# A change to a kernel

A Trainium2 kernel in raw Bass. Each change is traced through the code before it is run; then its result is given, and at the end why.

## The inputs

From the reference program:

~~~python
D_MODEL = 1024
BATCH = 1
SEQ = 256
DEPTH = 2
HEAD_DIM = 64
MIX_WIDTH = D_MODEL
N_HEADS_A = (MIX_WIDTH // 2) // (2 * HEAD_DIM)
DV_A = 2 * HEAD_DIM
N_HEADS_B = (MIX_WIDTH // 2) // HEAD_DIM
DILATED_PATTERNS = ((128, 1), (512, 4), (2048, 16))
N_HEADS_C = (MIX_WIDTH // 2) // HEAD_DIM
MOBA_BLOCK = 256
MOBA_TOPK = 3
MOBA_Q_CHUNK = 16
N_HEADS_D = (MIX_WIDTH // 2) // HEAD_DIM
FORGET_BIAS_INIT = 4.0
Q_BLOCK = 128
NUM_BUCKETS = 32
MAX_DISTANCE = 128
N_BIAS_HEADS = max(N_HEADS_A + N_HEADS_B, N_HEADS_C)
D_FF = -(-8 * D_MODEL // (3 * 256)) * 256
LN_EPS = 1e-5
DEEPNORM_ALPHA = (2 * DEPTH) ** 0.25
DEEPNORM_BETA = (8 * DEPTH) ** -0.25
ATTN_SCALE = HEAD_DIM ** -0.5
AB_SIZES = [N_HEADS_A * 2 * HEAD_DIM, N_HEADS_A * 2 * HEAD_DIM, N_HEADS_A * DV_A,
            N_HEADS_B * HEAD_DIM, N_HEADS_B * HEAD_DIM, N_HEADS_B * HEAD_DIM]
CD_SIZES = [N_HEADS_C * HEAD_DIM] * 3 + [N_HEADS_D * HEAD_DIM] * 3 + [N_HEADS_D]
IN_AB = sum(AB_SIZES)
NA_KH = 8
def setup_inputs(seed=0):
    out = dict(first_inputs(seed))
    for name, value in second_inputs(seed + 1).items():
        if name != "x":
            out[name + "_2"] = value
    return out
def setup_inputs(seed=0):
    import zlib
    import numpy as np
    out = dict(_drawn_inputs(seed))
    spreads = {}
    factors = {'b_ada': 3.955,
     'diff_subln_g': 8.0,
     'forget_b': 32.056,
     'b_ada_2': 2.797,
     'norm_g_2': 8.0,
     'qk_norm_g_2': 8.0,
     'na_rpb_2': 8.0,
     'wa_sink_2': 8.0}
    for name, (base, spread) in spreads.items():
        noise = np.random.default_rng([zlib.crc32(name.encode()), seed]).standard_normal(out[name].shape)
        drawn = base * np.exp(spread * noise) if base else spread * noise
        out[name] = jnp.asarray(drawn.astype(out[name].dtype))
    for name, factor in factors.items():
        out[name] = (out[name] * factor).astype(out[name].dtype)
    return out
~~~

## The kernel

This version passes the check below. Parts that the changes do not touch are left out, as marked.

~~~python
from contextlib import ExitStack
import numpy as np
import concourse.bass as bass
from concourse import mybir
F32 = mybir.dt.float32
F32R = mybir.dt.float32r
ALU = mybir.AluOpType
ACT = mybir.ActivationFunctionType
AX = mybir.AxisListType
P = 128
D = 1024
NT = D // P
T = 256
DFF = 2816
NF = DFF // P
DEPTH = 2
HD = 64
CW = 256
KC = 8
# ... lines 20 to 30 left out
AW = 512
AK = KC * CW // AW
AG = KC // AK
# ... lines 34 to 45 left out
    for kv in range(2):
# ... lines 47 to 83 left out
    def __init__(self, sem, credit=0):
        self.sem, self.total, self.credit = sem, credit, credit
    def take(self, n):
        at = self.total
        self.total += n
        return at
class At:
    def __init__(self, reg, u, unroll, n):
        self.reg, self.u, self.unroll, self.n = reg, u, unroll, n
    def __call__(self, f):
        first = f(self.u)
        if self.reg is None:
            return first
        steps = [f(self.u + self.unroll * k) for k in range(self.n)]
        by = steps[1] - steps[0]
        assert all(b - a == by for a, b in zip(steps, steps[1:])), steps
        return self.reg * by + first if by else first
def each(eng, lo, hi, unroll, body, chain=None, links=0):
    for s in range(lo, hi):
        body(At(None, s, 1, 1))
class Chain:
    def __init__(self, eng, sem):
        self.eng, self.sem, self.k, self.reg, self.per = eng, sem, 0, None, 0
# ... lines 107 to 111 left out
    def mark(self, ins):
        self.k += 1
        ins.then_inc(self.sem, 1)
        return self.k
    def wait(self, k):
        self.eng.wait_ge(self.sem, self.reg * self.per + k if self.reg is not None else k)
    def link(self, ins):
        self.wait(self.mark(ins))
# ... lines 120 to 122 left out
        self.k0, self.kt, self.c0, self.cw, self.order = k0, kt, c0, cw, order
        self.pieces = []
class Piece:
    def __init__(self, g, chunk, k0, kt):
        self.g, self.chunk, self.k0, self.kt = g, chunk, k0, kt
class Stage:
    def __init__(self, kind, *, ada=None, bias=None, bias_in=None, chunks=None, diff=None,
                 first=None, gain=None, gain_b=None, gate=None, groups=None, h_wait=None, half=None, hidden=None,
                 hi=None, host=None, items=None, koff=None, ktile=None, last_ln=None, layer=None, hosted=None,
                 mm=None, n=None, name=None, nblk=None, need=None, normed=None, o_wait=None, out=None, pairs=None,
# ... lines 133 to 135 left out
        self.kind, self.ada, self.bias, self.bias_in = kind, ada, bias, bias_in
        self.chunks, self.diff, self.first, self.gain, self.gain_b = chunks, diff, first, gain, gain_b
        self.gate, self.groups, self.h_wait, self.half, self.hidden = gate, groups, h_wait, half, hidden
        self.hi, self.host, self.items, self.koff, self.ktile = hi, host, items, koff, ktile
        self.last_ln, self.layer, self.hosted, self.mm, self.n = last_ln, layer, hosted, mm, n
        self.name, self.nblk, self.need, self.normed, self.o_wait, self.out = name, nblk, need, normed, o_wait, out
        self.pairs, self.q_in, self.qoff, self.qtile, self.ready = pairs, q_in, qoff, qtile, ready
        self.rmm, self.ro, self.root, self.rows, self.sums, self.scale = rmm, ro, root, rows, sums, scale
        self.shift, self.silu, self.sink, self.sq, self.steps = shift, silu, sink, sq, steps
        self.take, self.unroll, self.vblk, self.vcol, self.vrow = take, unroll, vblk, vcol, vrow
# ... lines 146 to 152 left out
        self.what, self.chunk, self.grp, self.host, self.n = what, chunk, grp, host, n
class Rows:
    def __init__(self, chunks, host, grp):
        self.chunks, self.host, self.grp = chunks, host, grp
# ... lines 157 to 160 left out
        self.bias, self.sink, self.diff, self.out = bias, sink, diff, out
# ... lines 162 to 165 left out
        self.g, self.u, self.host, self.gg, self.ug = g, u, host, gg, ug
# ... lines 167 to 170 left out
def _build(nc, ctx, a, c, out):
    def sem(name):
        return ctx.enter_context(nc.semaphore(name))
    def sb(name, shape, dt=F32):
        return ctx.enter_context(nc.sbuf_tensor(name, shape, dt))
    X = sb("X", [P, NT, 2 * T])
# ... lines 177 to 181 left out
    T1 = sb("tmp1", [P, 2, 2 * T])
    T2 = sb("tmp2", [P, 2, 2 * T])
    RB = sb("rstd", [P, 2 * T])
    ident = sb("ident", [P, P])
# ... lines 186 to 192 stand in the diff
    G_COLS = sb("gain_cols", [P, 112])
# ... lines 194 to 200 stand in the diff
    FB = sb("forget_bias", [8, 1])
    NSINK = sb("neg_sink", [P, 16])
    MX = sb("min_part", [P, 4])
    NM = sb("neg_max", [P, 4])
# ... lines 205 to 243 left out
    LROW = region("lambda_rows", [P, 4, HD])
# ... lines 245 to 255 left out
    BANK = [ctx.enter_context(nc.psum_tensor(f"bank{b}", [P, 512], F32)) for b in range(8)]
    PAIR = [(BANK[0], BANK[1]), (BANK[2], BANK[3])]
    B_T, B_STAT, B_ADA = (BANK[4], BANK[5]), BANK[6], BANK[7]
# ... lines 259 to 261 left out
    na_dram = nc.dram_tensor("na_skew", (64, NA_LINE), F32, kind="Internal").ap()
    landed = [sem(f"chunk_landed{i}") for i in range(RAW)]
# ... lines 264 to 270 stand in the diff
    tokens_in = sem("tokens_in")
    TURN_BANKS = (3, 4, 5, 6, 1, 0, 3, 4)
    setup_act, t5_rows, region_free = sem("x_turned"), sem("t5_rows_ready"), sem("lambda_done")
    skew_out, skew_src, na_out = sem("skew_out"), sem("skew_src"), sem("na_out")
    silu_done, cols_done = sem("silu_done"), sem("cols_done")
# ... lines 276 to 300 left out
    CHUNKS, PIECES, GROUPS, ADA = [], [], [], []
# ... lines 302 to 305 left out
    def chunk(kind, w, k0, kt, c0, cw=CW, order=None):
        ch = Chunk(len(CHUNKS), kind, w, k0, kt, c0, cw, order)
# ... lines 308 to 324 left out
    def vectors(ch):
        m, at = ch.order
        return 1 if m < 2 or (m == 3 and at * AW >= 5 * D) else 2
    def ada_chunk():
        m, k = ada_at["m"], ada_at["c"]
        ch = chunk("a", view(W["ada"][m]), AK * (k % AG), AK, AW * (k // AG), AW, order=(m, k // AG))
# ... lines 331 to 337 left out
    def add(kind, **k):
# ... lines 339 to 348 left out
    def mod(kind, ada, shift, scale, n, gain=None, gain_b=None, last_ln=False):
# ... lines 350 to 362 left out
    def ffn(w_in, w_out, n, ada, gate, half, hosted, first):
        steps, host = [], hosted
# ... lines 365 to 372 left out
        for m in range(4):
            cs = [chunk("g", view(w_out), k, min(KC, NF - k), CW * m) for k in range(0, NF, KC)]
            groups.append(Rows(chunks=cs, host=ada_chunk() if host and m < 3 else None,
                               grp=group("dve")))
# ... lines 377 to 379 left out
    def w_out(w, n, ada, gate, first, hosted):
        groups = [Rows(chunks=[chunk("g", view(w), 0, KC, CW * m)], host=ada_chunk() if m < hosted else None,
                       grp=group("dve")) for m in range(4)]
        add("proj", n=n, groups=groups, ada=ada, gate=gate, half=False, hidden=False, first=first,
            ready=o_done.total, x_out=x_ready.take(1),
            need=need(ada, gate))
    def qkv(w, items, n, hosted, q_n, layer):
        st = add("qkv", n=n, items=[], ready=h_ready.total, first=n == T, layer=layer)
        for c0, what in items:
            if what[0] == "forget":
                st.items.append(Item(what=what, chunk=chunk("f", view(w), 0, KC, c0, 8), grp=None, host=None, n=n))
            else:
                ch = chunk("g", view(w), 0, KC, c0)
                host = ada_chunk() if len(st.items) < hosted else None
                st.items.append(Item(what=what, chunk=ch, grp=group("act"), host=host,
# ... lines 395 to 400 stand in the diff
        return [Half(n=0, p=p, qt=qt, nb=nblk(qt), q=qtile(p), k=ktile(p), qoff=qoff, koff=koff, vblk=vblk,
                     vcol=vcol(p), vw=vw, vrow=vrow, bias=bias and (lambda hh, p=p, qt=qt: bias(p, hh, qt)),
                     sink=None if sink is None else sink(p), diff=diff, out=out(p))
# ... lines 404 to 420 left out
        at = 0
# ... lines 422 to 424 left out
    def causal_heads(q, k, vcol, out_tile, bias, diff=False):
        return heads(lambda p: q + p, lambda p: k + p, lambda p: vcol + P * p, lambda p: out_tile + p, bias,
                     diff=diff, nblk=lambda qt: qt + 1, vrow=D)
    def t5(h0):
        def bias(p, hh, qt):
            at = T * h0(p, hh) + (P if qt == 0 else 0)
            return BT[:, at:at + P * (qt + 1)]
        return bias
    add("setup")
    ada_run(8)
    mod("mod", 0, 0, 1, T)
# ... lines 436 to 442 stand in the diff
    w_out(a["w_o"][0], T, 0, 2, True, 4)
    mod("ln", 0, 3, 4, T, gain=0, gain_b=32)
    ffn(a["w_ffn_in"][0], a["w_ffn_out"][0], T, 0, 5, False, True, True)
    mod("ln", 1, 0, 1, T, gain=8, gain_b=40)
# ... lines 447 to 453 stand in the diff
    FORGET = PLAN[-1].halves[8:]
    w_out(a["w_o"][1], T, 1, 2, True, 3)
# ... lines 456 to 458 left out
    for l in range(DEPTH):
        last = l == DEPTH - 1
        n = 2 * T
        mod("rms", 2 + l, 0, 1, n, gain=64 + 24 * l)
        ffn(a["w_ffn_up_2"][l, 0], a["w_ffn_down_2"][l, 0], n, 2 + l, 2, True, True, False)
# ... lines 464 to 470 stand in the diff
            root=qn_root.take(1), out=qn_out.take(13), rmm=rope_mm.take(7), ro=rope_out.take(7),
            q_in=state["q_in"], bias_in=bias_in.total)
# ... lines 473 to 477 left out
        if not last:
            one = dict(nblk=lambda qt: 2, qoff=T, koff=T, vblk=2, bias=None)
            halves += heads(lambda p: p, lambda p: p, lambda p: P * p, lambda p: p, **one)
            halves += heads(lambda p: 4 + p, lambda p: 5 + p // 2, lambda p: 512 + HD * (p // 2), lambda p: 4 + p,
# ... lines 482 to 488 stand in the diff
    assert len(ADA) == sum(ADA_CHUNKS), len(ADA)
    def raw_ap(n, kt, cw):
        return RAWS[:, n % RAW, 0:kt * cw].rearrange("p (t n) -> p t n", t=kt)
    def wait_landed(eng, at, f):
        eng.wait_ge(landed[f(at.u).n % RAW], at(lambda s: 16 * (f(s).n // RAW + 1)))
# ... lines 494 to 497 left out
        ch = p.chunk
# ... lines 499 to 511 left out
    def wait_slot(eng, at, f):
        if f(at.u).n < RAW:
            return
        before = lambda s: CHUNKS[f(s).n - RAW]
        if before(at.u).kind == "g":
            wait_split(eng, at, lambda s: before(s).pieces[-2])
            if at.reg is not None:
                eng.sem_inc(sp_waited, 1)
            wait_split(eng, at, lambda s: before(s).pieces[-1])
        else:
            eng.wait_ge(ada_used if before(at.u).kind == "a" else forget_used,
                        at(lambda s: before(s).raw_order + 1))
        if at.reg is not None:
            eng.sem_inc(sp_waited, 1)
    def unroll(s):
        return 4 if s.host else 2
    act_waited, pool_waited, sp_waited = sem("act_waited"), sem("pool_waited"), sem("sp_waited")
    def wait_apart(eng, on, value, count):
        eng.wait_ge(on, value)
        eng.sem_inc(count, 1)
    block = ctx.enter_context(nc.Block())
    @block.sync
    def _(sp):
        def load(at, f):
# ... lines 536 to 538 left out
            sp.dma_start(raw_ap(ch.n, ch.kt, ch.cw), src).then_inc(landed[ch.n % RAW], 16)
        def load_one(ch):
            load(At(None, 0, 1, 1), lambda s: ch)
        def ffn_in(s):
            def step(at):
                load(at, lambda k: s.steps[k].g)
                if s.host:
                    load(at, lambda k: s.steps[k].host)
                load(at, lambda k: s.steps[k].u)
# ... lines 548 to 551 left out
        def bias(s, part, parts):
# ... lines 553 to 579 left out
        for s, after in zip(PLAN, PLAN[1:] + [None]):
# ... lines 581 to 602 left out
    def _(pool):
        chain = Chain(pool, pool_chain)
        def const(dst, src):
            pool.dma_start(dst, src).then_inc(const_in, 16)
        def setup():
            for t in credited:
                pool.sem_inc(t.sem, t.credit)
# ... lines 610 to 628 left out
            pool.dma_start(t5_dram.rearrange("r n l -> n r l"),
                           T5ROW[:, None, :].broadcast_to([N_T5, T5_COPIES, BIAS_L])).then_inc(skew_out, 16)
# ... lines 631 to 640 left out
        def ffn_in(s):
            def step(at):
                t = at(lambda k: 2 * k)
                pool.wait_ge(act_hi.sem, at(lambda k: s.hi + k + 1))
                pool.tensor_tensor(AL[:, bass.ds(t, 2), 0:s.n], T2[:, :, 0:s.n],
                                   AH[:, bass.ds(t, 2), 0:s.n].bitcast(F32), ALU.subtract
                                   ).then_inc(act_ready.sem, 1)
            each(pool, 0, 10, unroll(s), step)
            step(At(None, 10, 1, 1))
        for s in PLAN:
# ... lines 651 to 658 left out
            elif s.kind == "attn":
                if s.sub:
                    pool.wait_ge(skew_out, 48)
                    pool.dma_start(na_dram, na_lines.rearrange("h w -> (h w)").rearrange("(o n) -> o n", o=1)
# ... lines 663 to 691 stand in the diff
                before = lambda s: GROUPS[f(s).n - 2]
                pe.wait_ge(before(at.u).tally.sem, at(lambda s: before(s).done))
        def features(at, f, grp, kt_all, k_base, xh, xl, n, width=2, left=None, ready=None):
            ch = f(at.u)
            for i, pc in enumerate(ch.pieces):
                wait_split(pe, at, lambda s: f(s).pieces[i])
                wh = WH[:, pc.g % SPLIT, :].rearrange("p (t n) -> p t n", n=CW)
                wl = WL[:, pc.g % SPLIT, :].rearrange("p (t n) -> p t n", n=CW)
                for k in range(pc.kt):
# ... lines 701 to 703 left out
                    for j in range(width):
                        ins = product(PAIR[grp.n % 2][j][:, 0:n], kk, wh[:, k, j * P:(j + 1) * P],
                                      wl[:, k, j * P:(j + 1) * P], xh[:, kk, 0:n], xl[:, kk, 0:n],
                                      kk == 0, kk == kt_all - 1)
# ... lines 708 to 713 stand in the diff
                    o = bank_of(tt)[:, at_col(tt):at_col(tt) + cw]
                    first = kk == 0 and at_col(tt) == 0
                    h, lo = HH[:, kk, tt * P:(tt + 1) * P], HL[:, kk, tt * P:(tt + 1) * P]
                    mm(o, h, wh[:, k, col:col + cw], first, False)
# ... lines 718 to 721 left out
        def modulated(last):
            return lambda kk: pe.wait_ge(h_ready.sem, last - NT + kk + 1)
        def qkv(s):
            for it in s.items:
                ch, grp = it.chunk, it.grp
                ready = modulated(s.ready) if it is s.items[0] else None
                if it.what[0] == "forget":
                    wait_landed(pe, one, lambda _: ch)
# ... lines 730 to 735 left out
                wait_bank(one, lambda _: grp)
                pair = PAIR[grp.n % 2]
                if it.what[0] == "v":
                    part = tokens(ch, grp, s.n, 0, CW, lambda tt: pair[tt // 2], lambda tt: CW * (tt % 2))
                    features(one, lambda _: ch, grp, KC, 0, HH, HL, s.n, 0, part)
                elif it.what[0] == "kv":
                    part = tokens(ch, grp, s.n, P, P, lambda tt: pair[1], lambda tt: P * tt)
                    features(one, lambda _: ch, grp, KC, 0, HH, HL, s.n, 1, part)
# ... lines 744 to 758 stand in the diff
            each(pe, 1, 11, unroll(s), step)
        def proj(s, norm):
            xh, xl, kt = (AH, AL, NF) if s.hidden else (HH, HL, NT)
# ... lines 762 to 766 left out
            def two(at):
                for b in range(2):
                    grp = lambda k: s.groups[2 * k + b]
                    wait_bank(at, lambda k: grp(k).grp)
                    for j in range(len(grp(0).chunks)):
# ... lines 772 to 778 stand in the diff
                two(At(None, k, 1, 1))
        def setup():
# ... lines 781 to 788 left out
            mm(BANK[2][0:N_T5, 0:BIAS_L], TABLE[:, :], ONEHOT[:, :], True, True).then_inc(setup_mm, 1)
# ... lines 790 to 809 left out
        def squares(s, t, bank):
            pe.wait_ge(stat_in.sem, s.stat_in + t + 1)
            mm(bank[:, 0:s.n], ones[:, :], T1[:, t % 2, 0:s.n], t == 0, t == NT - 1).then_inc(stat_mm.sem, 1)
# ... lines 813 to 819 left out
        def qk_norm(s):
# ... lines 821 to 826 left out
            for i, (t, w) in enumerate(s.items):
                if i >= 2:
                    pe.wait_ge(qn_out.sem, s.out + i - 1)
                mm(B_T[i % 2][:, 0:w], HEAD_ROWS[:, P * t:P * t + P], RB[0:26, 0:w], True, True).then_inc(qn_mm.sem, 1)
            for r in range(5):
# ... lines 832 to 835 left out
                mm(BANK[2 + r % 2][:, 0:T], rotate[:, :], src, True, True).then_inc(rope_mm.sem, 1)
            pe.wait_ge(rope_out.sem, s.ro + 1)
            for kv in range(2):
                mm(BANK[kv][:, :], dup[kv][:, :], KB[:, 4, :], True, True).then_inc(rope_mm.sem, 1)
        def attn(s):
# ... lines 841 to 884 left out
            def sub_sums():
                for j in range(2):
                    pe.wait_ge(sub_sq, j + 1)
                    pe.wait_ge(copied.sem, s.sub_cp + j - 1)
                    mm(B_T[(s.sub_cp + j) % 2][:, :], ones[:, :], T1[:, j, :], True, True).then_inc(sub_mm, 1)
# ... lines 890 to 893 left out
            pe.wait_ge(ada_out, s.hosted // AG)
# ... lines 895 to 906 left out
        def finish(s):
            pe.wait_ge(x_ready.sem, s.x)
            for b in range(4):
                q, f0 = b // 2, 4 * (b % 2)
                for t in range(4):
                    ins = pe.transpose(BANK[b][:, P * t:P * t + P], X[:, f0 + t, P * q:P * q + P], ident[:, :])
                ins.then_inc(out_mm, 1)
        for before, s, after in zip([None] + PLAN, PLAN, PLAN[1:] + [None]):
# ... lines 915 to 924 stand in the diff
            elif s.kind == "ffn_in":
# ... lines 926 to 935 left out
    def _(act):
# ... lines 937 to 942 stand in the diff
            wait_landed(act, at, lambda s: f(s).chunk)
            act.wait_ge(piece_used.sem, at(lambda s: f(s).g + 1))
            act.activation(WH[:, p.g % SPLIT, 0:p.kt * CW].rearrange("p (t n) -> p t n", n=CW),
                           raw_ap(ch.n, ch.kt, CW)[:, p.k0:p.k0 + p.kt, :], ACT.Copy).then_inc(hi_done, 1)
# ... lines 947 to 954 left out
        def setup():
# ... lines 956 to 968 left out
                rows(ROWS[4][1:9, hf * HD:(hf + 1) * HD], a["qk_norm_g_2"].rearrange("l j d -> (l j) d"))
# ... lines 970 to 979 stand in the diff
                half = (i // 4) * T
                act.activation(X[:, 2 * (i % 4):2 * (i % 4) + 2, half:half + T],
                               BANK[b][:, :].rearrange("p (t n) -> p t n", t=2), ACT.Copy).then_inc(setup_act, 1)
            act.wait_ge(lam_sum, 1)
            act.activation(LAM[:, 2:4], LAM[:, 0:2], ACT.Exp).then_inc(lam_exp, 1)
        def square(s, t):
            act.wait_ge(stat_mm.sem, s.stat + t - 1)
            act.activation(T1[:, t % 2, 0:s.n], X[:, t, 0:s.n], ACT.Square).then_inc(stat_in.sem, 1)
# ... lines 988 to 992 left out
        def stats(s, before):
# ... lines 994 to 998 left out
            act.wait_ge(stat_mm.sem, s.stat + NT)
            bank, eps = (B_T[0], EPS[:, 0:1]) if s.kind == "ln" else (B_STAT, EPS[:, 1:2])
            act.activation(RB[:, 0:s.n], bank[:, 0:s.n], ACT.Sqrt, bias=eps, scale=1.0 / D).then_inc(rstd_sq.sem, 1)
        def modulate(s):
            act.wait_ge(ada_out, s.need)
# ... lines 1004 to 1018 left out
        def qkv(s):
            if s.layer == 0:
                act.wait_ge(skew_out, 48)
            for it in s.items:
                if it.what[0] == "forget":
                    forget_logs()
# ... lines 1025 to 1030 stand in the diff
                    dst, t = (QB if kind == "q" else KB), it.what[1]
                    for j in range(2):
                        ins = act.activation(dst[:, t + j, 0:n], pair[j][:, 0:n], ACT.Copy,
                                             scale=-SCALE if s.first and kind == "q" else 1.0)
                elif kind == "v":
                    row = D if s.first else 640
                    v = VB[:, 0:n // P * row].rearrange("p (b n) -> p b n", n=row)
                    for j in range(n // T):
                        ins = act.activation(v[:, 2 * j:2 * j + 2, it.what[1]:it.what[1] + CW],
                                             pair[j][:, :].rearrange("p (b n) -> p b n", b=2), ACT.Copy)
                else:
                    v = VB[:, :].rearrange("p (b n) -> p b n", n=640)
                    act.activation(KB[:, 4, :], pair[0][:, :], ACT.Copy)
# ... lines 1044 to 1049 stand in the diff
                t = at(lambda k: 2 * k)
                wait_apart(act, act32.sem, at(lambda k: s.a32 + k + 1), act_waited)
                act.activation(AH[:, bass.ds(t, 2), 0:n], T2[:, :, 0:n], ACT.Copy).then_inc(act_hi.sem, 1)
            def step(at):
                gg = s.steps[at.u].gg
                for i in range(KC // PIECE):
                    ahead(at, lambda k: s.steps[k].g.pieces[i], split, late)
                used(at, lambda k: s.steps[k].g.pieces[-1])
                act.wait_ge(act32.sem, at(lambda k: s.a32 + k))
                act.activation(T1[:, 0, 0:n], PAIR[gg.n % 2][0][:, 0:n], ACT.Silu)
                act.activation(T1[:, 1, 0:n], PAIR[gg.n % 2][1][:, 0:n], ACT.Silu).then_inc(silu_g.sem, 1)
                act.wait_ge(silu_g.sem, at(lambda k: s.silu + k + 1))
# ... lines 1062 to 1067 stand in the diff
        def proj(s, norm):
            for m, g in enumerate(s.groups):
# ... lines 1070 to 1077 stand in the diff
            act.wait_ge(fg_abs, 1)
            chain.link(act.activation(FD_ABS, FD_ABS, ACT.Exp, scale=-1.0))
            act.activation(FD_ABS, FD_ABS, ACT.Ln, bias=1.0).then_inc(fg_exp, 1)
# ... lines 1081 to 1090 left out
        def attn(s):
            hs = s.halves
            def exp(h):
                first = 2 * (h.n % 2)
# ... lines 1095 to 1100 left out
                for hh in range(2) if h.sink is not None else ():
                    act.activation(ES[:, first + hh:first + hh + 1], SINK[:, h.sink + hh:h.sink + hh + 1], ACT.Exp,
                                   bias=NM[:, first + hh:first + hh + 1]).then_inc(sink_done.sem, 1)
# ... lines 1104 to 1108 left out
            def copy(h):
                for k in range(h.slots):
# ... lines 1111 to 1117 left out
                    act.activation(PT[:, slot % 4, 0:nb, :], bank[:, 0:P * nb].rearrange("p (b n) -> p b n", n=P),
                                   ACT.Copy).then_inc(copied.sem, 1)
# ... lines 1120 to 1124 left out
            def sub_roots():
# ... lines 1126 to 1131 left out
                act.sem_inc(sub_rt, 1)
# ... lines 1133 to 1140 left out
                    sub_roots()
        for before, s, after in zip([None] + PLAN, PLAN, PLAN[1:] + [None]):
# ... lines 1143 to 1148 stand in the diff
                    stats(s, before)
                if not s.last_ln:
# ... lines 1151 to 1161 left out
            elif s.kind == "finish":
                for b in (0, 2):
                    act.wait_ge(out_mm, b + 1)
                    act.activation(OUTR[:, b // 2, 0:512], BANK[b][:, :], ACT.Copy).then_inc(out_cp, 1)
    @block.vector
# ... lines 1167 to 1173 stand in the diff
        def flush():
            while late:
                g = late.pop(0)
# ... lines 1177 to 1229 stand in the diff
            dve.wait_ge(setup_mm, 1)
            at = 0
# ... lines 1232 to 1237 left out
            dve.sem_inc(cols_done, 1)
# ... lines 1239 to 1248 left out
            dve.wait_ge(silu_done, 1)
        def lambdas():
            dve.wait_ge(setup_mm, 2)
            dve.scalar_tensor_tensor(out=T5ROW[:, :], in0=BANK[2][0:N_T5, 0:BIAS_L], scalar=-1.0, in1=T5MASK[:, :],
                                     op0=ALU.mult, op1=ALU.add).then_inc(t5_rows, 1)
            pairs = LROW[:, :, :].rearrange("p (a b) d -> p a b d", b=2)
            chain.link(dve.tensor_tensor(LPROD[:, :, :], pairs[:, :, 0, :], pairs[:, :, 1, :], ALU.mult))
            dve.tensor_reduce(LAM[:, 0:2], LPROD[:, :, :], AX.X, ALU.add).then_inc(lam_sum, 1)
            dve.wait_ge(lam_exp, 1)
            ins = dve.scalar_tensor_tensor(out=LAM[:, 4:5], in0=LAM[:, 3:4], scalar=LAMBDA_INIT, in1=LAM[:, 2:3],
                                           op0=ALU.subtract, op1=ALU.subtract)
            chain.link(ins)
            dve.sem_inc(region_free, 1)
            dve.wait_ge(setup_act, 8)
        def flat(ap):
            return ap.rearrange("p o n -> p (o n)")
        def norm(s):
            n, ad = s.n, AD[s.ada]
            rms = s.kind == "rms"
            if rms:
                nv = n // T
                g = G_COLS[:, s.gain:s.gain + 8][:, :, None].broadcast_to([P, 8, nv])
                chain.link(dve.tensor_tensor(GS[:, :, 0:nv], ad[:, 8 * s.scale:8 * s.scale + 8, 0:nv], g, ALU.mult))
            if s.kind == "ln":
                dve.wait_ge(mean_mm.sem, s.mean + 1)
                for t in range(NT):
                    dve.scalar_tensor_tensor(out=X[:, t, 0:n], in0=B_STAT[:, 0:n], scalar=-1.0 / D, in1=X[:, t, 0:n],
                                             op0=ALU.mult, op1=ALU.add).then_inc(centred.sem, 1)
                dve.wait_ge(centred.sem, s.cen + NT)
# ... lines 1278 to 1306 left out
            each(dve, 0, 8, 2, tile, chain if linked else None, 2)
            if s.kind == "ln":
                dve.drain().then_inc(x_ready.sem, 1)
# ... lines 1310 to 1316 stand in the diff
                dve.wait_ge(act_ready.sem, at(lambda k: s.ready + k))
                pair = PAIR[s.steps[at.u].ug.n % 2]
                for j in range(2):
                    ins = dve.tensor_tensor(T2[:, j, 0:n], T1[:, j, 0:n], pair[j][:, 0:n], ALU.mult)
# ... lines 1321 to 1339 stand in the diff
                    chain.link(dve.tensor_scalar(GS[:, :, 0:n // T], ad[:, 8 * s.gate:8 * s.gate + 8, 0:n // T], 0.5,
                                                 None, ALU.mult))
                if s.first:
# ... lines 1343 to 1348 left out
                else:
                    for j in range(2):
                        t = 2 * m + j
                        for v in range(n // T):
                            cols = slice(v * T, v * T + T)
                            gate = GS[:, t, v:v + 1] if s.half else ad[:, 8 * s.gate + t, v:v + 1]
                            ins = dve.scalar_tensor_tensor(out=X[:, t, cols], in0=pair[j][:, cols], scalar=gate,
# ... lines 1356 to 1362 stand in the diff
                o, r = OF[:, 2 * j:2 * j + 2, :], T2[:, j, :].rearrange("p (t n) -> p t n", t=2)
                chain.link(dve.reciprocal(r, r))
                chain.link(dve.scalar_tensor_tensor(out=o, in0=o, scalar=E_COLS[:, 0:1], in1=r, op0=ALU.mult,
# ... lines 1366 to 1369 left out
        def forget_cum():
# ... lines 1371 to 1376 left out
            chain.link(dve.drain())
# ... lines 1378 to 1381 left out
            dve.tensor_scalar(NCUM, CUM, -1.0, None, ALU.mult).then_inc(fg_cum, 1)
        def qk_norm(s):
# ... lines 1384 to 1390 left out
            for i, (t, w) in enumerate(s.items):
                x = QB[:, t, 0:w] if t < 8 else KB[:, t - 8, 0:w]
                k = 1 + 4 * s.layer + (0 if t < 4 else 2 if t < 8 else 1 if t < 12 else 3)
                dve.wait_ge(qn_mm.sem, s.mm + i + 1)
                dve.scalar_tensor_tensor(out=x, in0=x, scalar=E_COLS[:, k:k + 1], in1=B_T[i % 2][:, 0:w],
                                         op0=ALU.mult, op1=ALU.mult).then_inc(qn_out.sem, 1)
            dve.wait_ge(qn_out.sem, s.out + 13)
            for r in range(5):
# ... lines 1399 to 1402 left out
                dve.tensor_tensor(x, x, T1[:, r % 2, 0:T], ALU.add).then_inc(rope_out.sem, 1)
            for kv in range(2):
                dve.wait_ge(rope_mm.sem, s.rmm + 6 + kv)
                dve.tensor_copy(KB[:, 5 + kv, :], BANK[kv][:, :]).then_inc(rope_out.sem, 1)
        def attn(s):
            dve.wait_ge(bias_in.sem, s.bias_in)
            hs = s.halves
            def maxima(h):
                first, nk = 2 * (h.n % 2), P * h.nb
# ... lines 1412 to 1427 left out
                for hh in range(2) if h.bias else ():
                    j, w = first + hh, min(nk, T)
                    if free:
                        chain.wait(marks[hh])
# ... lines 1432 to 1436 left out
            def row_scale(h):
# ... lines 1438 to 1443 left out
                first, nk = 2 * (h.n % 2), P * h.nb
# ... lines 1445 to 1453 left out
            def join(h):
                first, nk = 2 * (h.n % 2), P * h.nb
                dve.wait_ge(second.sem, h.second + 1)
                dve.scalar_tensor_tensor(out=PR[:, first, 0:nk], in0=PR[:, first, 0:nk], scalar=RI[:, first:first + 1],
                                         in1=PR[:, first + 1, 0:nk], op0=ALU.mult, op1=ALU.add).then_inc(probs.sem, 1)
# ... lines 1459 to 1480 left out
        for s in PLAN:
            if s.kind == "setup":
# ... lines 1483 to 1492 stand in the diff
                    dve.wait_ge(ada_out, s.need)
                norm(s)
            elif s.kind == "qkv":
                for it in s.items:
# ... lines 1497 to 1505 stand in the diff
                proj(s)
# ... lines 1507 to 1534 left out
~~~

## The check

Each version is built for the chip and then run in the instruction-level simulator with its race detector on. The run must end, and the outputs must be finite and agree with the reference within bounds. A version can fail by a data race, a semaphore race, a deadlock, NaN or inf, wrong values, a read of memory that it has not written, or a refusal by the build. The simulator fills memory that was never written with NaN and refuses most reads of bytes that still belong to an earlier tile. The race detector takes semaphore waits and drains, with what follows from them, as order. Queue order serves between TensorE's matmuls and transposes, except in the row-tile case below; on another engine it does not order a compute instruction's write after an earlier compute instruction's read, whatever the distance. It also counts as data races, when nothing orders them, two engines on one PSUM bank and 32-partition quadrant, reads included; two matmuls from different row tiles of one tiling mode into one bank and quadrant; and two Pool instructions in which different Q7 cores both read or both write the same 16 partitions, the cores being counted from each operand's start partition. A wait on an engine's compute instruction covers its earlier compute instructions. Most reads of SBUF or PSUM bytes last written under another tensor's name are refused, padding included.

## Change 1, to the kernel above

~~~diff
--- before.py
+++ after.py
@@ -186,7 +186,7 @@
     ones = sb("ones", [P, P])
     head_cols = sb("head_cols", [P, 50])
     rotate = sb("rotate", [P, P])
-    SILU_C = sb("silu_c", [P, 24])
+    SILU_C = sb("silu_c", [P, NT, 32])
     C_COLS = sb("c_cols", [P, 24])
     B1 = sb("b_ada_cols", [P, 2, 48])
     B2 = sb("b_ada2_cols", [P, 2, 72])
@@ -194,7 +194,8 @@
     E_COLS = sb("head_gain_cols", [P, 9])
     AD = [sb("ada0", [P, 48, 1]), sb("ada1", [P, 48, 1]), sb("ada2", [P, 72, 2]), sb("ada3", [P, 72, 2])]
     GS = sb("gain_scale", [P, NT, 2])
-    ACC = sb("ada_partial", [P, 2, 2, AW])
+    ASUM = sb("ada_sums", [P, AW])
+    APART = sb("ada_joined", [P, AW // P, 2])
     EPS = sb("eps", [P, 2])
     SINK = sb("sink", [P, 16])
     LAM = sb("lam", [P, 8])
@@ -264,7 +265,7 @@
     hi_done = sem("hi_done")
     lo_done = (sem("lo_done_even"), sem("lo_done_odd"))
     piece_used = Tally(sem("piece_used"), SPLIT)
-    ada_used, ada_sum, ada_out = sem("ada_used"), sem("ada_sum"), sem("ada_out")
+    ada_used, ada_copied, ada_sum, ada_out = sem("ada_used"), sem("ada_copied"), sem("ada_sum"), sem("ada_out")
     forget_used = sem("forget_chunk_used")
     ev_act, ev_dve = Tally(sem("evac_act"), 2), Tally(sem("evac_dve"), 2)
     const_in, rows_in, setup_mm = sem("const_in"), sem("rows_in"), sem("setup_mm")
@@ -395,6 +396,7 @@
                                      n=q_n if what[0] == "q" else n))
         st.done = ev_act.total
         st.hosted = len(ADA)
+        assert st.hosted % AG == 0
         state.update(q_in=st.done, normed=None, hosted=st.hosted)
     def heads(qtile, ktile, vcol, out, bias, sink=None, diff=False, nblk=lambda qt: 4, qoff=0, koff=0, vblk=0,
               vrow=640, vw=P):
@@ -436,7 +438,7 @@
     qkv(a["w_in_ab"][0],
         [(0, ("q", 0)), (256, ("q", 2)), (512, ("k", 0)), (768, ("k", 2)), (1024, ("v", 0)), (1280, ("v", 256)),
          (1536, ("q", 4)), (1792, ("q", 6)), (2048, ("k", 4)), (2304, ("k", 6)), (2560, ("v", 512)),
-         (2816, ("v", 768))], T, 12, T, 0)
+         (2816, ("v", 768))], T, 8, T, 0)
     add("bias", what="t5", rows=(0, 12), take=bias_in.take(16 * 9))
     attention(causal_heads(0, 0, 0, 0, t5(lambda p, hh: p), diff=True)
               + causal_heads(4, 4, 512, 4, t5(lambda p, hh: 4 + 2 * p + hh)), sub=(10, 11, 12))
@@ -447,7 +449,7 @@
     qkv(a["w_in_cd"][0],
         [(0, ("q", 0)), (256, ("q", 2)), (3072, ("forget",)), (512, ("k", 0)), (768, ("k", 2)), (1024, ("v", 0)),
          (1280, ("v", 256)), (1536, ("q", 4)), (1792, ("q", 6)), (2048, ("k", 4)), (2304, ("k", 6)),
-         (2560, ("v", 512)), (2816, ("v", 768))], T, 8, T, 1)
+         (2560, ("v", 512)), (2816, ("v", 768))], T, 9, T, 1)
     add("bias", what="t5", rows=(12, 8), take=bias_in.take(16 * 9))
     attention(causal_heads(0, 0, 0, 0, t5(lambda p, hh: 2 * p + hh))
               + causal_heads(4, 4, 512, 4, lambda p, hh, qt: CAUSAL[:, T - P * (qt + 1):T]))
@@ -464,7 +466,7 @@
         mod("rms", 2 + l, 3, 4, n, gain=64 + 24 * l + 8)
         qkv(a["w_in_2"][l],
             [(0, ("q", 0)), (256, ("q", 2)), (512, ("q", 4)), (768, ("q", 6)), (1024, ("k", 0)),
-             (1280, ("k", 2)), (1536, ("v", 0)), (1792, ("v", 256)), (2048, ("kv",))], n, 8, T if last else n, 2 + l)
+             (1280, ("k", 2)), (1536, ("v", 0)), (1792, ("v", 256)), (2048, ("kv",))], n, 8 if last else 7, T if last else n, 2 + l)
         add("bias", what="na", layer=l, take=bias_in.take(16 * 39))
         tiles = [(i, 2 * T) for i in (12, 8, 9, 10, 11)] + [(i, T if last else n) for i in (4, 5, 6, 7, 0, 1, 2, 3)]
         add("qk_norm", layer=l, items=tiles, sq=qn_sq.take(13), sums=qn_sums.take(13), mm=qn_mm.take(13),
@@ -482,7 +484,7 @@
                             sink=lambda p: 8 * l + 2 * p, vw=HD, **one)
         attention(halves)
         n2 = T if last else 2 * T
-        w_out(a["w_out_2"][l], n2, 2 + l, 5, False, 0)
+        w_out(a["w_out_2"][l], n2, 2 + l, 5, False, 0 if last else 4)
         mod("rms", 2 + l, 6, 7, n2, gain=64 + 24 * l + 16)
         ffn(a["w_ffn_up_2"][l, 1], a["w_ffn_down_2"][l, 1], n2, 2 + l, 8, True, not last, False)
     add("finish")
@@ -663,29 +665,32 @@
                                    .broadcast_to([64, NA_LINE])).then_inc(na_out, 16)
     @block.tensor
     def _(pe):
-        closed, one = {"at": 0}, At(None, 0, 1, 1)
+        to_turn, one = [], At(None, 0, 1, 1)
         def mm(o, w, x, start, stop):
             return pe.matmul(o, w, x, start=start, stop=stop, skip_group_check=True)
         def product(o, kt, wh, wl, xh, xl, start, stop):
             mm(o, wh, xh, start, False)
             mm(o, wh, xl, False, False)
             return mm(o, wl, xh, False, stop)
-        def ada(at, f):
-            close(f(at.u).raw_order)
-        def close(a):
-            while closed["at"] < a // AG:
-                sum_rows(closed["at"])
-                closed["at"] += 1
-        def sum_rows(g):
-            nv = vectors(ADA[AG * g])
-            pe.wait_ge(ada_used, AG * (g + 1))
-            if g > 0:
+        def ada(ch):
+            wait_landed(pe, one, lambda _: ch)
+            g, first = ch.raw_order // AG, ch.raw_order % AG * AK
+            if first == 0 and g > 0:
                 pe.wait_ge(ada_out, g)
-            for j in range(AW // P):
-                for v in range(nv):
-                    ins = mm(B_ADA[:, j * nv + v:j * nv + v + 1],
-                             ACC[:, g % 2, v, j * P:(j + 1) * P], ones[:, 0:1], True, True)
-            ins.then_inc(ada_sum, 1)
+            w = raw_ap(ch.n, AK, AW)
+            for k in range(AK):
+                ins = mm(B_ADA[32 * k:32 * k + 32, :], SILU_C[:, first + k, :], w[:, k, :], first == 0,
+                         first + k >= KC - AK)
+            ins.then_inc(ada_used, 1)
+            if first:
+                to_turn.append(g)
+        def turn_sums():
+            while to_turn:
+                g = to_turn.pop(0)
+                pe.wait_ge(ada_copied, g + 1)
+                for j in range(AW // P):
+                    ins = pe.transpose(B_ADA[:, P * j:P * j + P], ASUM[:, P * j:P * j + P], ident[:, :])
+                ins.then_inc(ada_sum, 1)
         def wait_bank(at, f):
             g = f(at.u)
             if g.n >= 2:
@@ -708,6 +713,8 @@
                     if left:
                         ins = left(wh, wl, k, kk)
                 ins.then_inc(piece_used.sem, 1)
+                if i == len(ch.pieces) - 2:
+                    turn_sums()
         def tokens(ch, grp, n, col, cw, bank_of, at_col):
             def part(wh, wl, k, kk):
                 for tt in range(n // P):
@@ -744,15 +751,14 @@
                 else:
                     features(one, lambda _: ch, grp, KC, 0, HH, HL, it.n, ready=ready)
                 if it.host:
-                    ada(one, lambda _: it.host)
-            if s.hosted:
-                close(s.hosted)
+                    ada(it.host)
+            turn_sums()
         def ffn_in(s):
             def step(at, ready=None):
                 wait_bank(at, lambda k: s.steps[k].gg)
                 features(at, lambda k: s.steps[k].g, s.steps[at.u].gg, KC, 0, HH, HL, s.n, ready=ready)
                 if s.host:
-                    ada(at, lambda k: s.steps[k].host)
+                    ada(s.steps[at.u].host)
                 wait_bank(at, lambda k: s.steps[k].ug)
                 features(at, lambda k: s.steps[k].u, s.steps[at.u].ug, KC, 0, HH, HL, s.n)
             step(At(None, 0, 1, 1), modulated(s.h_wait))
@@ -772,7 +778,7 @@
                         features(at, lambda k: grp(k).chunks[j], grp(at.u).grp, kt, KC * j, xh, xl, s.n,
                                  ready=hidden if s.hidden and at.u == 0 and b == 0 else None)
                     if grp(at.u).host:
-                        ada(at, lambda k: grp(k).host)
+                        ada(grp(at.u).host)
                     if b or at.u:
                         sums(norm, 2 * at.u + b - 1, s.groups[2 * at.u + b - 1].grp.done)
             for k in range(2):
@@ -915,10 +921,12 @@
             if s.kind == "setup":
                 setup()
             elif s.kind == "ada":
+                pe.wait_ge(silu_done, 1)
                 for ch in s.chunks:
-                    ada(one, lambda _, ch=ch: ch)
-                close(s.hosted)
+                    ada(ch)
+                    turn_sums()
             elif s.kind in ("ln", "rms"):
+                turn_sums()
                 stats(s, before)
             elif s.kind == "qkv":
                 qkv(s)
@@ -937,6 +945,15 @@
         chain = Chain(act, act_chain)
         late = list(range(SPLIT))
         one = At(None, 0, 1, 1)
+        to_copy = []
+        def ada(ch):
+            if ch.raw_order % AG == AG - 1:
+                to_copy.append(ch.raw_order // AG)
+        def copy_sums():
+            while to_copy:
+                g = to_copy.pop(0)
+                act.wait_ge(ada_used, AG * (g + 1))
+                act.activation(ASUM[:, :], B_ADA[:, :], ACT.Copy).then_inc(ada_copied, 1)
         def split(at, f):
             p = f(at.u)
             ch = p.chunk
@@ -970,10 +987,8 @@
             for dst, src in ((XIN, a["x"]), (CIN, a["ctx_2"])):
                 act.dma_start(dst[:, :, :], src.rearrange("a (q p) d -> p (a q) d", p=P)).then_inc(tokens_in, 16)
             act.wait_ge(cols_done, 1)
-            act.activation(SILU_C[:, 0:8], C_COLS[:, 0:8], ACT.Silu)
-            pairs = SILU_C[:, 8:24].rearrange("p (t v) -> p t v", v=2)
-            for v in range(2):
-                ins = act.activation(pairs[:, :, v], C_COLS[:, 8 + 8 * v:16 + 8 * v], ACT.Silu)
+            for v in range(3):
+                ins = act.activation(SILU_C[:, :, v], C_COLS[:, 8 * v:8 * v + 8], ACT.Silu)
             ins.then_inc(silu_done, 1)
             for i, b in enumerate(TURN_BANKS):
                 act.wait_ge(setup_mm, 3 + i)
@@ -1025,6 +1040,7 @@
                     continue
                 for p in it.chunk.pieces:
                     ahead(one, lambda _: p, split, late)
+                copy_sums()
                 used(one, lambda _: it.chunk.pieces[-1])
                 pair, kind, n = PAIR[it.grp.n % 2], it.what[0], it.n
                 if kind in "qk":
@@ -1044,6 +1060,9 @@
                     ins = act.activation(v[:, :, 512:640], pair[1][:, :].rearrange("p (b n) -> p b n", b=4),
                                          ACT.Copy)
                 ins.then_inc(ev_act.sem, 1)
+                if it.host:
+                    ada(it.host)
+            copy_sums()
         def ffn_in(s):
             n = s.n
             def hidden_hi(at):
@@ -1062,6 +1081,9 @@
                 act.sem_inc(ev_act.sem, 1)
                 for i in range(KC // PIECE):
                     ahead(at, lambda k: s.steps[k].u.pieces[i], split, late)
+                if s.host:
+                    ada(s.steps[at.u].host)
+                    copy_sums()
                 hidden_hi(at)
             each(act, 0, 10, unroll(s), step)
             step(At(None, 10, 1, 1))
@@ -1070,8 +1092,12 @@
                 for ch in g.chunks:
                     for p in ch.pieces:
                         ahead(one, lambda _: p, split, late)
+                    copy_sums()
                     if m and ch is g.chunks[0]:
                         squares(norm, m - 1, s.groups[m - 1].grp.done)
+                if g.host:
+                    ada(g.host)
+            copy_sums()
         def forget_logs():
             act.wait_ge(forget_used, 1)
             act.activation(FD, B_STAT[0:8, 0:T], ACT.Identity, bias=FB[:, 0:1]).then_inc(fg_x, 1)
@@ -1143,6 +1169,9 @@
             if s.kind == "setup":
                 setup()
             elif s.kind == "ada":
+                for ch in s.chunks:
+                    ada(ch)
+                    copy_sums()
                 flush()
             elif s.kind in ("mod", "ln", "rms"):
                 if s.kind != "mod":
@@ -1167,7 +1196,7 @@
     def _(dve):
         chain = Chain(dve, dve_chain)
         late = list(range(SPLIT))
-        closed = {"read": 0, "acc": [0, 0]}
+        to_join = []
         one = At(None, 0, 1, 1)
         def split(at, f):
             split_low(dve, at, f)
@@ -1177,53 +1206,27 @@
                 split(one, lambda _: PIECES[g])
         def used(at, f):
             dve.wait_ge(piece_used.sem, at(lambda s: f(s).g + SPLIT + 1))
-        def ada(at, f, part=0, parts=1):
-            ch = f(at.u)
-            g, first = ch.raw_order // AG, ch.raw_order % AG * AK
-            if part == 0:
-                if first and g > closed["read"]:
-                    close(ch.raw_order)
-                wait_landed(dve, at, f)
-                if first == 0 and g >= 2:
-                    dve.wait_ge(ada_sum, g - 1)
-            w, nv = raw_ap(ch.n, AK, AW), vectors(ch)
-            for k in range(AK * part // parts, AK * (part + 1) // parts):
-                for v in range(nv):
-                    acc = ACC[:, g % 2, v, :]
-                    i = first + k if ch.order[0] < 2 else 8 + 2 * (first + k) + v
-                    if first + k == 0:
-                        ins = dve.tensor_scalar(acc, w[:, k, :], SILU_C[:, i:i + 1], None, ALU.mult)
-                    else:
-                        chain.wait(closed["acc"][v])
-                        ins = dve.scalar_tensor_tensor(out=acc, in0=w[:, k, :], scalar=SILU_C[:, i:i + 1], in1=acc,
-                                                       op0=ALU.mult, op1=ALU.add)
-                    closed["acc"][v] = chain.mark(ins)
-            if part == parts - 1:
-                chain.wait(closed["acc"][nv - 1])
-                dve.sem_inc(ada_used, 1)
-        def ahead_of(at, f, host=None):
-            n = len(f(at.u).pieces)
-            for i in range(n):
+        def ada(ch):
+            if ch.raw_order % AG == AG - 1:
+                to_join.append(ch.raw_order // AG)
+        def ahead_of(at, f):
+            for i in range(len(f(at.u).pieces)):
                 ahead(at, lambda k: f(k).pieces[i], split, late)
-                if host:
-                    ada(at, host, i, n)
-        def close(a):
-            while closed["read"] < a // AG:
-                columns(closed["read"])
-                closed["read"] += 1
+        def join_sums():
+            while to_join:
+                columns(to_join.pop(0))
         def columns(g):
             m, at = ADA[AG * g].order
             nv, n = vectors(ADA[AG * g]), AW // P
             bias = (B1 if m < 2 else B2)[:, m % 2, :]
             dve.wait_ge(ada_sum, g + 1)
-            b = bias[:, n * at:n * at + n]
-            if nv == 2:
-                b = b[:, :, None].broadcast_to([P, n, 2])
-                o, i = AD[m][:, n * at:n * at + n, :], B_ADA[:, 0:2 * n].rearrange("p (c v) -> p c v", v=2)
-            else:
-                o, i = AD[m][:, n * at:n * at + n, 0], B_ADA[:, 0:n]
-            dve.tensor_tensor(o, i, b, ALU.add).then_inc(ada_out, 1)
+            b, v0 = bias[:, n * at:n * at + n], 0 if m < 2 else 1
+            parts = B_ADA[:, :].rearrange("p (c q r) -> p c r q", q=AK, r=32)[:, :, v0:v0 + nv, :]
+            chain.link(dve.tensor_reduce(APART[:, :, 0:nv], parts, AX.X, ALU.add))
+            dve.tensor_tensor(AD[m][:, n * at:n * at + n, 0:nv], APART[:, :, 0:nv],
+                              b[:, :, None].broadcast_to([P, n, nv]), ALU.add).then_inc(ada_out, 1)
         def setup():
+            chain.link(dve.memset(SILU_C[:, :, :], 0.0))
             dve.memset(ZERO[:, :], 0.0)
             dve.memset(EPS[:, 0:1], LN_EPS)
             dve.memset(EPS[:, 1:2], NORM_EPS)
@@ -1310,7 +1313,7 @@
         def ffn_in(s):
             n = s.n
             def step(at):
-                ahead_of(at, lambda k: s.steps[k].g, (lambda k: s.steps[k].host) if s.host else None)
+                ahead_of(at, lambda k: s.steps[k].g)
                 ahead_of(at, lambda k: s.steps[k].u)
                 used(at, lambda k: s.steps[k].u.pieces[-1])
                 dve.wait_ge(silu_g.sem, at(lambda k: s.silu + k + 1))
@@ -1321,19 +1324,16 @@
                 ins.then_inc(act32.sem, 1)
                 dve.wait_ge(act32.sem, at(lambda k: s.a32 + k + 1))
                 dve.sem_inc(ev_dve.sem, 1)
-            if s.host:
-                step(At(None, 0, 1, 1))
-                step(At(None, 1, 1, 1))
-                each(dve, 2, 10, unroll(s), step, chain, unroll(s) * (KC - 1))
-            else:
-                each(dve, 0, 10, 2, step)
-            step(At(None, 10, 1, 1))
+                if s.host:
+                    ada(s.steps[at.u].host)
+                    join_sums()
+            each(dve, 0, 11, 2, step)
         def proj(s):
             n, ad = s.n, AD[s.ada]
             dve.wait_ge(ada_out, s.need)
             for m, g in enumerate(s.groups):
                 for ch in g.chunks:
-                    ahead_of(one, lambda _: ch, (lambda _: g.host) if g.host and ch is g.chunks[-1] else None)
+                    ahead_of(one, lambda _: ch)
                 used(one, lambda _: g.chunks[-1].pieces[-1])
                 pair = PAIR[g.grp.n % 2]
                 if m == 0 and s.half:
@@ -1356,7 +1356,11 @@
                                                            in1=X[:, t, cols], op0=ALU.mult, op1=ALU.add)
                 chain.link(ins)
                 dve.sem_inc(g.grp.tally.sem, 1)
+                join_sums()
+                if g.host:
+                    ada(g.host)
             dve.sem_inc(x_ready.sem, 1)
+            join_sums()
         def sub_norm():
             dve.wait_ge(sub_rt, 1)
             for j in range(2):
@@ -1483,10 +1487,10 @@
                 setup()
             elif s.kind == "ada":
                 for ch in s.chunks:
-                    ada(one, lambda _, ch=ch: ch)
+                    ada(ch)
+                    join_sums()
                     if ch is s.chunks[3]:
                         lambdas()
-                close(s.hosted)
                 flush()
             elif s.kind in ("mod", "ln", "rms"):
                 if s.need:
@@ -1497,9 +1501,11 @@
                     if it.what[0] == "forget":
                         forget_cum()
                         continue
-                    ahead_of(one, lambda _: it.chunk, (lambda _: it.host) if it.host else None)
-                if s.hosted:
-                    close(s.hosted)
+                    ahead_of(one, lambda _: it.chunk)
+                    join_sums()
+                    if it.host:
+                        ada(it.host)
+                join_sums()
             elif s.kind == "ffn_in":
                 ffn_in(s)
             elif s.kind == "proj":
~~~

### Trace

1. The diff, hunk by hunk.
- `SILU_C` becomes [P, 8, 32]. `ACC` goes; `ASUM` [P, 512] and `APART` [P, 4, 2] arrive. Semaphore `ada_copied` is new.
- The plan gets `assert st.hosted % AG == 0`, and hosted counts change: qkv 12→8, 8→9, 8→7 (not last); `w_out` 0→4 (not last).
- PE: `ada` multiplies raw chunks into `B_ADA` (bank 7). `turn_sums` transposes `ASUM` back into `B_ADA`, and its calls go into `features`, `qkv`, the "ada" stage and ln/rms.
- ACT: three Silu columns are written, and `copy_sums` copies `B_ADA` to `ASUM`. It is called in qkv, ffn_in, proj and the "ada" stage.
- DVE: the accumulation is removed. `join_sums`/`columns` reduce `B_ADA` into `APART`, then `AD`. `SILU_C` is zeroed in setup.

2. Constants. AK = 8·256/512 = 4, and AG = 8/4 = 2. One group is two chunks, with `first` = 0 and then 4.

3. Does the new assert hold? The forget item takes a place in `st.items` but no host, so 9 gives 8 hosts. An ffn with hosts gives 11 + 3 = 14. After the first qkv: 8+8 = 16. After the second: 16+4+14+8 = 42. If the ffn call in the left-out lines is hosted, the third gives 42+3+14+14+7 = 80 and the fourth 80+4+14+14+8 = 120. All are even, and 120 is 24+24+36+36. The old counts also give 120.

4. Are the ada matmuls legal, and do they accumulate properly? `B_ADA[32 * k:32 * k + 32, :]` for k = 0..3 takes four quadrants. The stationary operand is [128, 32] and the moving one [128, 512], which is one full bank. The start flag is `first == 0`, so each quadrant is cleared once by chunk 0 and added to by chunk 1. The Trainium skill's PSUM page puts the zero region at bank × quadrants written, so k = 1's start leaves k = 0's sums alone. Row groups are the same for all, so no row tiles differ.

5. Does the arithmetic agree? Row 32q+v of `ASUM` is the partial sum q for vector v. After the transpose, free index 128c+32q+v is read through `"p (c q r) -> p c r q"`, and the reduction over q gives [P, 4, nv]. v0 = 0 for m < 2 and 1 otherwise. Silu column v is `C_COLS[:, 8 * v:8 * v + 8]`, the old 0:8, 8:16 and 16:24. The sums are equivalent. The reduce has one PSUM operand on VectorE, which is allowed.

6. Is `SILU_C` written before use? The memset is linked on DVE before `dve.sem_inc(cols_done, 1)`. ACT waits `cols_done`, and PE waits `silu_done`. Columns 3..31 stay zero, so no NaN enters.

7. Buffer reuse. The first matmul of group g waits `ada_out` ≥ g, so the previous group's reduce and add are finished. The next copy into `ASUM` waits `ada_used`, incremented by PE after the transposes were known complete through `ada_out`. `APART` is protected by the same chain. Bank 7 goes PE, ACT, PE, DVE with a semaphore at each turn.

8. Does the first handoff in the "ada" stage terminate? PLAN starts with `add("setup")` and then `ada_run(8)`. Each engine runs its setup first.

DVE, "ada" stage. At chunks[0], raw_order 0 gives 0 % 2 ≠ 1, so nothing is queued. At chunks[1], raw_order 1 queues group 0, and `join_sums()` calls `columns(0)`, whose wait is `dve.wait_ge(ada_sum, g + 1)`, that is 1. The call `if ch is s.chunks[3]: lambdas()` comes two chunks later in program order.

PE, "ada" stage. Chunks 0 and 1 are multiplied and `ada_used` reaches 2. `to_turn` holds 0. `turn_sums` then waits `pe.wait_ge(ada_copied, g + 1)`, that is 1, before the transposes that increment `ada_sum`.

ACT. `ada_copied` is incremented only in `copy_sums`, first called in ACT's "ada" stage at chunks[1]. That follows ACT's `setup()`, which ends with `act.wait_ge(lam_sum, 1)` and the Exp into `LAM[:, 2:4]`.

9. Who raises `lam_sum`? The printed producer is `dve.tensor_reduce(LAM[:, 0:2], ...).then_inc(lam_sum, 1)` inside `lambdas()`, and `lambdas()` is called only after chunks[3]. The credits in Pool's setup go to tallies (`t.sem, t.credit`), whereas `lam_sum` is used as a plain semaphore.

The cycle is: DVE at chunks[1] waits `ada_sum` ≥ 1 from PE; PE waits `ada_copied` ≥ 1 from ACT; ACT waits `lam_sum` ≥ 1 from DVE's `lambdas()`, which is behind the DVE wait. The architecture page of the Trainium skill gives each engine its own instruction stream, and a wait blocks what follows on that stream, so nothing breaks the ring.

10. Was it open before? In the old code DVE's `ada` for chunks 0 to 2 waited only for landed data, its own chain and the setup values. `first and g > closed["read"]` at chunk 3 did call `close(3)`, hence `columns(0)` on `ada_sum` ≥ 1, but PE's old `sum_rows` needed only `ada_used` from DVE. ACT had no part in the sums, so its stop at `lam_sum` did no harm. The new ACT copy closes the ring.

11. Later places. In `features` the turn stands after piece len-2, while ACT's copy stands after `ahead` of all the chunk's pieces. Whether the last `ahead` needs PE's last piece depends on left-out lines, so nothing is concluded there. After proj, PE turns at the start of ln/rms, ACT copies at the end of proj, and DVE joins after its `x_ready` increment; these progress.

12. Weighing. Layout, values and reuse of bank 7 hold on the printed lines. The ring of step 8 contains only unconditional waits, occurs at the second ada chunk on every schedule, and precedes any output. The run is forecast to stop in a deadlock during the first "ada" stage.

Verdict before the run: it deadlocks (chance of passing: 4 in 100).

### Result

The version deadlocked.

~~~text
DeadlockException: Deadlock detected!
simulate(): machine quiescent with 26 timeline(s) still parked — deadlock:
  core 0 I-1245: parked on SemWait { wait: SyncWait { sync_type: semaphore, id: 120, ant_name: Some("t5_rows_ready"), wait_mode: sem_ge_imm, wait_value: Some(1), wait_reg: None }, receive_overhead_ns: 8 }
  core 0 I-1680: parked on SemWait { wait: SyncWait { sync_type: semaphore, id: 109, ant_name: Some("ada_copied"), wait_mode: sem_ge_imm, wait_value: Some(1), wait_reg: None }, receive_overhead_ns: 29 }
  core 0 I-18565: parked on SemWait { wait: SyncWait { sync_type: semaphore, id: 127, ant_name: Some("lambda_sums"), wait_mode: sem_ge_imm, wait_value: Some(1), wait_reg: None }, receive_overhead_ns: 8 }
[cut]
~~~

## Trying a fix

Steps 8 and 9 found it: the message parks `lambda_sums` and `ada_copied` at 1. `lambdas()` must precede the first join, so it moves to `chunks[0]`. Step 11's turn likely repeats the slip, ACT's copy following every `ahead`; it moves behind the last piece's increment.

~~~diff
--- before.py
+++ after.py
@@ -714,5 +714,5 @@
                         ins = left(wh, wl, k, kk)
                 ins.then_inc(piece_used.sem, 1)
-                if i == len(ch.pieces) - 2:
+                if i == len(ch.pieces) - 1:
                     turn_sums()
         def tokens(ch, grp, n, col, cw, bank_of, at_col):
@@ -1490,5 +1490,5 @@
                     ada(ch)
                     join_sums()
-                    if ch is s.chunks[3]:
+                    if ch is s.chunks[0]:
                         lambdas()
                 flush()
~~~

At `chunks[0]` nothing is queued to join, so `lambdas()` raises `lam_sum` and ACT reaches its copies. PE's turn now follows the increment for the chunk's last piece, so an `ahead` that waits for that piece can finish before the copy. The chief risks are that `lambdas()` relied on an order which the old `columns(0)` wait gave, and a race or wrong value in the new sums that the deadlock hid. Passing is likelier than not. Chance of passing: 70 in 100.

The patched version passed the check.

The pass confirms that calling `lambdas()` at `chunks[0]`, where nothing is queued to join, cures the ring; the patched version was not run on a chip. Moving PE's turn behind the last piece was a guess at the left-out `ahead` and was not run alone, so its need is unproven. It gives up PE's turning sums before a chunk's last piece; the accumulation on PE stays.

## Why change 1 failed

The deciding rule comes from the code and from the Trainium skill's architecture page: each engine has its own instruction stream, and they meet only through semaphores. A wait therefore holds back any later instruction of its stream that would release it.

Before the change ACT took no part in the sums: PE's `sum_rows(0)` needed only `ada_used` from DVE, so the late `lambdas()` was harmless. These waits are unconditional, so a chip would hang too.

The trace in hindsight. The forecast was right. Steps 8 and 9 decided it, naming the DVE, PE and ACT waits; DVE's wait on `ada_sum` does not appear in the part of the message that is printed.

Step 8 has one slip: "first called in ACT's "ada" stage at chunks[1]". `copy_sums()` is already called at chunks[0] with an empty list; its first increment belongs to chunks[1]. The ring is unchanged.

Recounted and holding: AK = 4, AG = 2, and hosts 16, 42, 80, 120.

Step 3 rested on a left-out ffn call, as it said. Step 11 left open whether ACT's last `ahead` needs PE's last piece. The stop came earlier, so the result does not settle it; the patched version turns after the last piece and lacks that arrangement.

To carry over. When a change adds an engine to a handoff, list the waits that engine must pass before its first part in it, and check that none is raised by an instruction queued behind the handoff's own wait on another engine.
